# A change to a kernel

A Trainium2 kernel in Tile for eight cores. Each change is traced through the code before it is run; then its result is given, and at the end why.

## The inputs

From the reference program:

~~~python
D_MODEL = 4096
BATCH = 1
SEQ = 512
DEPTH = 1
N_MEM = 256
D_MIX = D_MODEL
HEAD_DIM = 128
ATT_WIDTH = D_MIX // 2
ATT_HEADS = ATT_WIDTH // HEAD_DIM
ATT_KV_HEADS = 4
KV_WIDTH = ATT_KV_HEADS * HEAD_DIM
WINDOW = 128
BLOCK = 128
ROPE_THETA = 500000.0
ROT_DIM = HEAD_DIM // 4
LRU_WIDTH = D_MIX // 4
LRU_BLOCKS = 8
LRU_BLOCK_DIM = LRU_WIDTH // LRU_BLOCKS
CONV_WIDTH = 4
CONV_PAD = (2, 1)
LRU_C = 8.0
MEM_HEADS = 4
MEM_WIDTH = D_MIX // 4
MEM_HEAD_DIM = MEM_WIDTH // MEM_HEADS
EPS = 1e-6
SPLIT_WIDTHS = [ATT_WIDTH, KV_WIDTH, KV_WIDTH, LRU_WIDTH, MEM_WIDTH, ATT_WIDTH, LRU_WIDTH, MEM_WIDTH]
IN_WIDTH = sum(SPLIT_WIDTHS)
kernel_name = "hymba_bidir_swa_rglru_memxattn"
_drawn_inputs = setup_float32
def setup_float32(seed: int = 0) -> dict:
    key = jax.random.key(0)
    ks = jax.random.split(key, 20)
    f32 = jnp.float32
    nrm = lambda k, shape, scale: jax.random.normal(k, shape, f32) * scale
    gain = lambda k, shape: 1.0 + 0.1 * jax.random.normal(k, shape, f32)
    u = jax.random.uniform(ks[11], (DEPTH, 2, LRU_WIDTH), f32, 0.9, 0.999)
    a0 = jnp.power(u, 1.0 / LRU_C)
    lam = jnp.log(a0) - jnp.log1p(-a0)
    return {
        "x": nrm(ks[0], (BATCH, SEQ, D_MODEL), 1.0),
        "mem": nrm(ks[1], (BATCH, N_MEM, D_MODEL), 1.0),
        "pre_norm_gain": gain(ks[2], (DEPTH, D_MODEL)),
        "w_in": nrm(ks[3], (DEPTH, D_MODEL, IN_WIDTH), D_MODEL ** -0.5),
        "att_sink": nrm(ks[4], (DEPTH, ATT_HEADS), 0.5),
        "conv_w": nrm(ks[5], (DEPTH, CONV_WIDTH, LRU_WIDTH), CONV_WIDTH ** -0.5),
        "conv_b": nrm(ks[6], (DEPTH, LRU_WIDTH), 0.02),
        "lru_w_a": nrm(ks[7], (DEPTH, 2, LRU_BLOCKS, LRU_BLOCK_DIM, LRU_BLOCK_DIM), LRU_BLOCK_DIM ** -0.5),
        "lru_b_a": nrm(ks[8], (DEPTH, 2, LRU_WIDTH), 0.02),
        "lru_w_x": nrm(ks[9], (DEPTH, 2, LRU_BLOCKS, LRU_BLOCK_DIM, LRU_BLOCK_DIM), LRU_BLOCK_DIM ** -0.5),
        "lru_b_x": nrm(ks[10], (DEPTH, 2, LRU_WIDTH), 0.02),
        "lru_lambda": lam,
        "mem_norm_gain": gain(ks[12], (DEPTH, D_MODEL)),
        "w_mem_kv": nrm(ks[13], (DEPTH, D_MODEL, 2 * MEM_WIDTH), D_MODEL ** -0.5),
        "att_out_gain": gain(ks[14], (DEPTH, ATT_WIDTH)),
        "lru_out_gain": gain(ks[15], (DEPTH, LRU_WIDTH)),
        "mem_out_gain": gain(ks[16], (DEPTH, MEM_WIDTH)),
        "w_out": nrm(ks[17], (DEPTH, D_MIX, D_MODEL), D_MIX ** -0.5),
        "post_norm_gain": gain(ks[18], (DEPTH, D_MODEL)),
    }
def setup_float32(seed=0):
    import zlib
    import numpy as np
    out = dict(_drawn_inputs(seed))
    spreads = {}
    factors = {'att_sink': 8.0, 'lru_b_a': 38.373, 'lru_b_x': 23.35}
    for name, (base, spread) in spreads.items():
        noise = np.random.default_rng([zlib.crc32(name.encode()), seed]).standard_normal(out[name].shape)
        drawn = base * np.exp(spread * noise) if base else spread * noise
        out[name] = __import__('jax').numpy.asarray(drawn.astype(out[name].dtype))
    for name, factor in factors.items():
        out[name] = (out[name] * factor).astype(out[name].dtype)
    return out
def setup_inputs():
    return {k: jnp.asarray(v).astype(jnp.bfloat16) for k, v in setup_float32(0).items()}
~~~

## The kernel

This version passes the check below.

~~~python
import numpy as np
from concourse import mybir, bass
AX = ("core_a", "core_b", "hbm")
ACT = mybir.ActivationFunctionType
OP = mybir.AluOpType
AXL = mybir.AxisListType
RING = 11
def input_shard_spec():
    return {
        "x": (None, None, AX),
        "mem": (None, None, AX),
        "pre_norm_gain": (None, AX),
        "mem_norm_gain": (None, AX),
        "att_sink": (None, AX),
        "conv_w": (None, None, AX),
        "conv_b": (None, AX),
        "lru_w_a": (None, None, AX, None, None),
        "lru_b_a": (None, None, AX),
        "lru_w_x": (None, None, AX, None, None),
        "lru_b_x": (None, None, AX),
        "lru_lambda": (None, None, AX),
        "att_out_gain": (None, AX),
        "lru_out_gain": (None, AX),
        "mem_out_gain": (None, AX),
        "w_out": (None, None, AX),
        "post_norm_gain": (None, AX),
    }
def _rope_tables():
    half = 16
    inv = np.power(np.float32(500000.0), -np.arange(half, dtype=np.float32) * 2.0 / 32)
    ang = np.arange(512, dtype=np.float32)[None, :] * inv[:, None]
    c, s = np.cos(ang), np.sin(ang)
    t = np.zeros((32, 2, 512), np.float32)
    t[:16, 0], t[16:, 0] = c, c
    t[:16, 1], t[16:, 1] = -s, s
    return t
def kernel(tc, ins, outs):
    nc = tc.nc
    bf = mybir.dt.bfloat16
    f32 = mybir.dt.float32
    out = outs[0]
    G8 = [list(range(8))]
    EPS = 1e-6
    pid = nc.partition_id()
    pair = (pid // 2) * 2
    w_in, w_kv, w_out = ins["w_in"], ins["w_mem_kv"], ins["w_out"]
    V, S, P, T = nc.vector, nc.scalar, nc.gpsimd, nc.tensor
    rope_d = nc.inline_tensor(_rope_tables(), name="rope_tab")
    E = mybir.EngineType
    SYNC = mybir.DependencyInfo(mybir.DependencyClass.Sync, mybir.DependencyReason.DATA)
    chain = []
    def paced(ins, depth):
        if len(chain) >= depth:
            tc.add_manual_dep(ins.ins, chain[-depth].ins.name, SYNC, reason="paced loads")
        chain.append(ins)
        return ins
    with (tc.sbuf_pool(name="sb", bufs=1) as sb, tc.psum_pool(name="pa", bufs=5) as pa, tc.psum_pool(name="pm", bufs=3) as pm,
          tc.manual_schedule(engines={E.PE, E.DVE, E.Activation, E.Pool, E.SP})):
        def acc():
            return pa.tile([128, 512], f32, name="acc", tag="acc")
        def mis(shape, dt=f32):
            return pm.tile(shape, dt, name="mis", tag="mis")
        def b2(shape, name):
            return sb.tile(shape, bf, name=name, tag="b2", bufs=5)
        def s4(shape, name):
            return sb.tile(shape, f32, name=name, tag="s4", bufs=5)
        def ring(shape, name):
            return sb.tile(shape, bf, name=name, tag="wring", bufs=RING)
        def wsrc(w, j, off, ncol):
            v = w[0, :, bass.ds(off, ncol)]
            return v.rearrange("(r j p) n -> j p r n", j=4, p=128)[j]
        def load256(w, name, j, off, depth=3):
            t = ring([128, 8, 256], f"{name}{j}")
            paced(nc.sync.dma_start(out=t[:], in_=wsrc(w, j, off, 256)), depth)
            return t
        def load128(tiles, name, j, off, depth=3):
            if j % 2 == 0:
                tiles.append(ring([128, 2, 8, 128], f"{name}{j}"))
            paced(nc.sync.dma_start(out=tiles[-1][:, j % 2], in_=wsrc(w_in, j, off, 128)), depth)
        gv = sb.tile([8, 128], bf, name="gv")
        S.dma_start(out=gv[0:4, :], in_=ins["pre_norm_gain"][0].rearrange("(a n) -> a n", n=128))
        S.dma_start(out=gv[4:8, :], in_=ins["mem_norm_gain"][0].rearrange("(a n) -> a n", n=128))
        xs = sb.tile([128, 4, 512], bf, name="xs")
        xsrc = ins["x"][0].rearrange("(r p) n -> p r n", p=128)
        for a in range(2):
            nc.sync.dma_start(out=xs[:, :, a * 256:(a + 1) * 256], in_=xsrc[:, :, a * 256:(a + 1) * 256])
        ms = b2([128, 2, 512], "ms")
        S.dma_start(out=ms[:], in_=ins["mem"][0].rearrange("(r p) n -> p r n", p=128))
        ident = sb.tile([128, 128], bf, name="ident")
        P.memset(ident[:], 0.0)
        P.affine_select(out=ident[:], in_=ident[:], compare_op=OP.not_equal, fill=1.0, base=0, pattern=[[-1, 128]], channel_multiplier=1)
        onesf = sb.tile([128, 128], f32, name="onesf")
        V.memset(onesf[:], 1.0)
        onesb = sb.tile([128, 1], bf, name="onesb")
        V.memset(onesb[:], 1.0)
        mhalf = sb.tile([128, 16], f32, name="mhalf")
        V.memset(mhalf[:], -0.5)
        ssx = sb.tile([128, 8], f32, name="ssx")
        V.memset(ssx[:], 0.0)
        xl = sb.tile([128, 516], f32, name="xl")
        V.memset(xl[:, 0:2], 0.0)
        V.memset(xl[:, 514:516], 0.0)
        identf = sb.tile([128, 128], f32, name="identf")
        V.tensor_copy(identf[:], ident[:])
        wq, wk, wx, wm = [], [], [], []
        wq.append(load256(w_in, "wq", 0, pid * 256))
        load128(wk, "wk", 0, pid * 64 + (pid % 2) * 448 + 2048)
        xTmt = [b2([128, 2, 512], f"xTm{j}") for j in range(2)]
        xTm = [xTmt[j // 2][:, j % 2, :] for j in range(4)]
        memTm = b2([128, 4, 256], "memTm")
        vps = mis([128, 32], bf)
        T.transpose(vps[:, 0:8], gv[:], ident[0:8, 0:8])
        gT = sb.tile([128, 8], f32, name="gT")
        V.tensor_copy(gT[:], vps[:, 0:8])
        for j in range(4):
            tp = mis([128, 512], bf)
            for r in range(4):
                T.transpose(tp[:, r * 128:(r + 1) * 128], xs[:, r, j * 128:(j + 1) * 128], ident[:])
            V.tensor_scalar(xTm[j], tp[:], gT[:, j:j + 1], None, OP.mult)
        for j2 in range(2):
            tp = mis([128, 2, 256], bf)
            for a in range(2):
                for r in range(2):
                    j = 2 * j2 + a
                    T.transpose(tp[:, a, r * 128:(r + 1) * 128], ms[:, r, j * 128:(j + 1) * 128], ident[:])
            for a in range(2):
                V.tensor_scalar(memTm[:, 2 * j2 + a, :], tp[:, a, :], gT[:, 4 + 2 * j2 + a:5 + 2 * j2 + a], None, OP.mult)
        junk = sb.tile([128, 512], bf, name="junk")
        for r in range(4):
            S.activation(junk[:], xs[:, r, :], ACT.Square, accum_out=ssx[:, r:r + 1])
        for r in range(2):
            S.activation(junk[:], ms[:, r, :], ACT.Square, accum_out=ssx[:, 4 + r:5 + r])
        xT = [sb.tile([128, 8, 512], bf, name=f"xT{j}", tag="xT", bufs=4) for j in range(4)]
        memT = sb.tile([128, 8, 4, 256], bf, name="memT", tag="m16")
        ssall = sb.tile([128, 8, 8], f32, name="ssall")
        kqall = sb.tile([128, 2, 8, 512], bf, name="kqall", tag="g16")
        mkvall = sb.tile([128, 16, 256], bf, name="mkvall")
        c1 = tc.collective(replica_groups=G8, shared_outs=[t[:] for t in xT] + [ssall[:], memT[:], kqall[:], mkvall[:]], sems=10)
        cc = c1.__enter__()
        def bcast(k, dst, src, paced_depth=None):
            inc = cc.remote_dma_broadcast_einops(dst, src, remote_sem=cc.sems[k], repeat="R p f -> S p R f")
            trig = cc.last_trigger
            cc.wait_inc(cc.sems[k], inc, acquire=[dst])
            if paced_depth is not None:
                paced(trig, paced_depth)
        bcast(0, xT[0][:], xTm[0], 99)
        wq.append(load256(w_in, "wq", 1, pid * 256))
        load128(wk, "wk", 1, pid * 64 + (pid % 2) * 448 + 2048)
        bcast(1, xT[1][:], xTm[1], 3)
        wq.append(load256(w_in, "wq", 2, pid * 256))
        bcast(4, ssall[:], ssx[:])
        load128(wk, "wk", 2, pid * 64 + (pid % 2) * 448 + 2048)
        bcast(2, xT[2][:], xTm[2], 3)
        wq.append(load256(w_in, "wq", 3, pid * 256))
        load128(wk, "wk", 3, pid * 64 + (pid % 2) * 448 + 2048)
        bcast(3, xT[3][:], xTm[3], 3)
        for j in range(4):
            load128(wx, "wx", j, pid * 128 + 3072)
        vec = sb.tile([16, 128], bf, name="vec")
        rows = {}
        n = 0
        for key, cnt in (("conv_w", 4), ("conv_b", 1), ("lru_b_a", 2), ("lru_b_x", 2), ("lru_lambda", 2),
                         ("att_out_gain", 2), ("lru_out_gain", 1), ("mem_out_gain", 1)):
            rows[key] = n
            src = ins[key]
            src = src[0] if len(src.shape) == 3 else src[0].rearrange("(a n) -> a n", n=128)
            S.dma_start(out=vec[n:n + cnt, :], in_=src)
            n += cnt
        nvec = n
        rope = sb.tile([32, 2, 512], f32, name="rope")
        S.dma_start(out=rope[:], in_=rope_d[:])
        lw = sb.tile([128, 4, 128], bf, name="lw")
        for d in range(2):
            S.dma_start(out=lw[:, d, :], in_=ins["lru_w_a"][0, d, 0])
            S.dma_start(out=lw[:, 2 + d, :], in_=ins["lru_w_x"][0, d, 0])
        sinkb = sb.tile([128, 2], bf, name="sinkb")
        S.dma_start(out=sinkb[:], in_=ins["att_sink"][0:1, :].to_broadcast([128, 2]))
        pgb = sb.tile([128, 512], bf, name="pgb")
        S.dma_start(out=pgb[:], in_=ins["post_norm_gain"][0:1, :].to_broadcast([128, 512]))
        mask = sb.tile([128, 384], f32, name="mask")
        P.memset(mask[:], 0.0)
        P.affine_select(out=mask[:], in_=mask[:], compare_op=OP.is_ge, fill=-1e30, base=0, pattern=[[1, 384]], channel_multiplier=-1)
        P.affine_select(out=mask[:], in_=mask[:], compare_op=OP.is_ge, fill=-1e30, base=256, pattern=[[-1, 384]], channel_multiplier=1)
        ps = [acc() for _ in range(3)]
        def phase_a(j, parts=(2, 0, 1)):
            for i in parts:
                for R in range(8):
                    lhs = wk[j // 2][:, j % 2, R, :] if i == 2 else wq[j][:, R, i * 128:(i + 1) * 128]
                    T.matmul(ps[i][:], lhs, xT[j][:, R, :], start=(j == 0 and R == 0), stop=(j == 3 and R == 7))
        def stream(lhs, src, dst, inserts=()):
            todo = dict(inserts)
            for n in range(32):
                if n in todo:
                    todo.pop(n)()
                j, R = divmod(n, 8)
                T.matmul(dst, lhs(j, R), src(j, R), start=(n == 0), stop=(n == 31))
            assert not todo, todo
        def xj(j, R):
            return xT[j][:, R, :]
        def stream_x(tiles, dst, inserts=()):
            stream(lambda j, R: tiles[j // 2][:, j % 2, R, :], xj, dst, inserts)
        phase_a(0)
        phase_a(1)
        vps = mis([128, 32], bf)
        T.transpose(vps[:, 0:nvec], vec[0:nvec, :], ident[0:nvec, 0:nvec])
        vecT = sb.tile([128, 16], f32, name="vecT")
        V.tensor_copy(vecT[:, 0:nvec], vps[:, 0:nvec])
        def col(key, i=0):
            return vecT[:, rows[key] + i:rows[key] + i + 1]
        ss6 = sb.tile([128, 8], f32, name="ss6")
        V.tensor_reduce(ss6[:], ssall[:].rearrange("p r c -> p c r"), AXL.X, OP.add)
        V.tensor_scalar(ss6[:], ss6[:], 1.0 / 4096, EPS, OP.mult, OP.add)
        rs6 = sb.tile([128, 8], f32, name="rs6")
        P.tensor_tensor(rs6[:], ss6[:], mhalf[:, 0:8], OP.pow)
        diag = s4([128, 6, 128], "diag")
        for r in range(6):
            V.tensor_scalar(diag[:, r, :], identf[:], rs6[:, r:r + 1], None, OP.mult)
        phase_a(2)
        rbc = sb.tile([128, 512], f32, name="rbc")
        rbm = sb.tile([128, 256], f32, name="rbm")
        bp = mis([128, 512])
        T.matmul(bp[:], onesf[:], diag[:, 0:4, :], start=True, stop=True)
        bp2 = mis([128, 512])
        T.matmul(bp2[:, 0:256], onesf[:], diag[:, 4:6, :], start=True, stop=True)
        S.copy(rbc[:], bp[:])
        S.copy(rbm[:], bp2[:, 0:256])
        lam = vecT[:, rows["lru_lambda"]:rows["lru_lambda"] + 2]
        sp = sb.tile([128, 8], f32, name="sp")
        V.tensor_scalar(sp[:, 0:2], lam, -1.0, None, OP.mult)
        V.tensor_tensor(sp[:, 2:4], lam, sp[:, 0:2], OP.min)
        S.activation(sp[:, 4:6], sp[:, 2:4], ACT.Exp)
        S.activation(sp[:, 6:8], sp[:, 4:6], ACT.Ln, bias=1.0)
        V.tensor_scalar(sp[:, 0:2], sp[:, 0:2], 0.0, None, OP.max)
        V.tensor_tensor(sp[:, 0:2], sp[:, 0:2], sp[:, 6:8], OP.add)
        Ap = sb.tile([128, 4], f32, name="Ap")
        V.tensor_scalar(Ap[:, 0:2], sp[:, 0:2], -4.0, None, OP.mult)
        V.tensor_scalar(Ap[:, 2:4], sp[:, 0:2], 4.0, None, OP.mult)
        hvec = sb.tile([128, 16], f32, name="hvec")
        V.tensor_scalar(hvec[:, 0:nvec], vecT[:, 0:nvec], 0.5, None, OP.mult)
        def hcol(key, i=0):
            return hvec[:, rows[key] + i:rows[key] + i + 1]
        sinkf = sb.tile([128, 2], f32, name="sinkf")
        V.tensor_copy(sinkf[:], sinkb[:])
        phase_a(3, (2,))
        kvq = b2([128, 2, 512], "kvq")
        V.tensor_tensor(kvq[:, 0, :], ps[2][:], rbc[:], OP.mult)
        bcast(5, kqall[:, 0], kvq[:, 0, :])
        for a in range(2):
            bcast(8 + a, memT[:, :, 2 * a:2 * a + 2, :].rearrange("p r j m -> p r (j m)"), memTm[:, 2 * a:2 * a + 2, :].rearrange("p j m -> p (j m)"))
        phase_a(3, (0, 1))
        for j in range(4):
            load128(wm, "wm", j, pid * 128 + 4096)
        wzl = []
        for j in range(4):
            load128(wzl, "wzl", j, pid * 128 + 7168)
        wmk = [load256(w_kv, "wmk", j, pid * 128 + (pid % 2) * 896) for j in range(4)]
        wza = [load256(w_in, "wza", j, pid * 256 + 5120) for j in range(4)]
        wzm = []
        for j in range(4):
            load128(wzm, "wzm", j, pid * 128 + 8192)
        wo = []
        for m in (4, 5, 0, 1, 2, 3, 6, 7):
            t = ring([128, 4, 512], f"wo{m}")
            paced(nc.sync.dma_start(out=t[:], in_=w_out[0, m * 512:(m + 1) * 512, :].rearrange("(a p) n -> p a n", p=128)), 3)
            wo.append((m, t))
        wo = dict(wo)
        qn = sb.tile([128, 2, 512], bf, name="qn")
        V.tensor_tensor(qn[:, 0, :], ps[0][:], rbc[:], OP.mult)
        V.tensor_tensor(qn[:, 1, :], ps[1][:], rbc[:], OP.mult)
        shuf = [(i + 16) % 32 for i in range(32)]
        def do_rope(t):
            sh = sb.tile([32, 512], bf, name="rsh")
            a = sb.tile([32, 512], bf, name="rt1")
            V.stream_shuffle(sh[:], t[0:32, :], shuf)
            V.tensor_tensor(a[:], t[0:32, :], rope[:, 0, :], OP.mult)
            V.tensor_tensor(sh[:], sh[:], rope[:, 1, :], OP.mult)
            V.tensor_tensor(t[0:32, :], a[:], sh[:], OP.add)
        do_rope(qn[:, 0, :])
        do_rope(qn[:, 1, :])
        xps = acc()
        stream_x(wx, xps[:])
        V.tensor_tensor(xl[:, 2:514], xps[:], rbc[:], OP.mult)
        kv = sb.tile([128, 2, 512], bf, name="kv")
        V.tensor_copy(kv[:], kqall[:, 0, bass.ds(pair, 2), :])
        kT = kv[:, 0, :]
        do_rope(kT)
        vsb = sb.tile([128, 4, 128], bf, name="vsb")
        def v_transp():
            vp = mis([128, 512], bf)
            for kb in range(4):
                T.transpose(vp[:, kb * 128:(kb + 1) * 128], kv[:, 1, kb * 128:(kb + 1) * 128], ident[:])
            S.copy(vsb[:], vp[:].rearrange("p (a b) -> p a b", a=4))
        mx = sb.tile([128, 8], f32, name="mx")
        nmx = sb.tile([128, 8], f32, name="nmx")
        es = sb.tile([128, 8], f32, name="es")
        dn = sb.tile([128, 8], f32, name="dn")
        rd = sb.tile([128, 8], f32, name="rd")
        yatt = sb.tile([128, 2, 512], bf, name="yatt")
        sq = sb.tile([128, 4, 512], bf, name="sq")
        scale = 128.0 ** -0.5
        smx, pns, pts, yps = {}, {}, {}, {}
        def span(i):
            klo, khi = max(0, i - 1) * 128, min(4, i + 2) * 128
            return klo, khi, khi - klo
        def score(h, i):
            u = h * 4 + i
            klo, khi, nk = span(i)
            mo = 128 if i == 0 else 0
            sps = mis([128, 512])
            T.matmul(sps[:, 0:nk], qn[:, h, i * 128:(i + 1) * 128], kT[:, klo:khi], start=True, stop=True)
            s_ = sb.tile([128, 384], f32, name="s_", bufs=4)
            V.tensor_tensor_reduce(s_[:, 0:nk], sps[:, 0:nk], mask[:, mo:mo + nk], scale, sinkf[:, h:h + 1], OP.add, OP.max, mx[:, u:u + 1])
            V.tensor_scalar(nmx[:, u:u + 1], mx[:, u:u + 1], -1.0, None, OP.mult)
            S.activation(s_[:, 0:nk], s_[:, 0:nk], ACT.Exp, bias=nmx[:, u:u + 1], accum_out=dn[:, u:u + 1])
            S.activation(es[:, u:u + 1], sinkf[:, h:h + 1], ACT.Exp, bias=nmx[:, u:u + 1])
            smx[u] = s_
        def norm_p(h):
            hs = slice(h * 4, h * 4 + 4)
            V.tensor_tensor(dn[:, hs], dn[:, hs], es[:, hs], OP.add)
            V.reciprocal(rd[:, hs], dn[:, hs])
            for i in range(4):
                nk, u = span(i)[2], h * 4 + i
                pn = sb.tile([128, 384], bf, name="pn", bufs=4)
                V.tensor_scalar(pn[:, 0:nk], smx[u][:, 0:nk], rd[:, u:u + 1], None, OP.mult)
                pns[u] = pn
        def transp_p(h, i):
            nk, u = span(i)[2], h * 4 + i
            ptp = mis([128, 384], bf)
            for b in range(nk // 128):
                T.transpose(ptp[:, b * 128:(b + 1) * 128], pns[u][:, b * 128:(b + 1) * 128], ident[:])
            pt = sb.tile([128, 384], bf, name="pt", bufs=4)
            S.copy(pt[:, 0:nk], ptp[:, 0:nk])
            pts[u] = pt
        def pv(h, i):
            if i == 0:
                yps[h] = acc()
            klo, khi, nk = span(i)
            for b in range(nk // 128):
                T.matmul(yps[h][:, i * 128:(i + 1) * 128], vsb[:, klo // 128 + b, :], pts[h * 4 + i][:, b * 128:(b + 1) * 128], start=(b == 0), stop=(b == nk // 128 - 1))
            if i == 3:
                V.tensor_copy(yatt[:, h, :], yps[h][:])
                S.activation(sq[:, h, :], yatt[:, h, :], ACT.Square)
        xc = sb.tile([128, 512], f32, name="xc")
        V.tensor_scalar(xc[:], xl[:, 0:512], col("conv_w", 0), col("conv_b"), OP.mult, OP.add)
        for i in range(1, 4):
            V.scalar_tensor_tensor(xc[:], xl[:, i:i + 512], col("conv_w", i), xc[:], OP.mult, OP.add)
        xcb = sb.tile([128, 512], bf, name="xcb")
        V.tensor_copy(xcb[:], xc[:])
        mps = acc()
        stream_x(wm, mps[:], {6: v_transp, 16: lambda: score(0, 0), 20: lambda: score(0, 1), 24: lambda: score(0, 2), 28: lambda: score(0, 3)})
        V.tensor_tensor(kvq[:, 1, :], mps[:], rbc[:], OP.mult)
        bcast(6, kqall[:, 1], kvq[:, 1, :])
        norm_p(0)
        zps_l = acc()
        tr = s4([128, 2, 512], "tr")
        ti = s4([128, 2, 512], "ti")
        la = s4([128, 2, 512], "la")
        lt = s4([128, 2, 512], "lt")
        def gate(d, k):
            g = mis([128, 512])
            T.matmul(g[:], lw[:, 2 * k + d, :], xcb[:], start=True, stop=True)
            S.activation((ti if k else tr)[:, d, :], g[:], ACT.Tanh, scale=0.5, bias=hcol("lru_b_x" if k else "lru_b_a", d))
        stream_x(wzl, zps_l[:], {1: lambda: gate(0, 0), 3: lambda: gate(1, 0), 5: lambda: gate(0, 1), 7: lambda: gate(1, 1),
                                 10: lambda: score(1, 0), 13: lambda: score(1, 1), 16: lambda: score(1, 2), 19: lambda: score(1, 3),
                                 22: lambda: transp_p(0, 0), 25: lambda: transp_p(0, 1), 28: lambda: transp_p(0, 2), 31: lambda: transp_p(0, 3)})
        norm_p(1)
        for d in range(2):
            S.activation(la[:, d, :], tr[:, d, :], ACT.Exp, scale=Ap[:, d:d + 1], bias=Ap[:, d:d + 1])
            S.activation(lt[:, d, :], tr[:, d, :], ACT.Tanh, scale=Ap[:, 2 + d:3 + d], bias=Ap[:, 2 + d:3 + d])
        def gate_evac(z, ysrc, hg, ydst):
            zz = s4([128, 2, 512], "zz")
            V.tensor_tensor(zz[:, 0, :], z, rbc[:], OP.mult)
            S.activation(zz[:, 1, :], zz[:, 0, :], ACT.Tanh, scale=0.5)
            V.scalar_tensor_tensor(zz[:, 0, :], zz[:, 1, :], 1.0, zz[:, 0, :], OP.add, OP.mult)
            V.scalar_tensor_tensor(ydst, ysrc, hg, zz[:, 0, :], OP.mult, OP.mult)
        mp = [acc(), acc()]
        mkv = b2([128, 2, 256], "mkv")
        def mem_proj(a, inserts):
            stream(lambda j, R: wmk[j][:, R, a * 128:(a + 1) * 128], lambda j, R: memT[:, R, j, :], mp[a][:, 0:256], inserts)
            V.tensor_tensor(mkv[:, a, :], mp[a][:, 0:256], rbm[:], OP.mult)
        def pv_head(h):
            for i in range(4):
                pv(h, i)
        mem_proj(0, {8: lambda: pv_head(0), 20: lambda: transp_p(1, 0), 24: lambda: transp_p(1, 1), 28: lambda: transp_p(1, 2)})
        V.tensor_tensor(tr[:], la[:], la[:], OP.mult)
        V.scalar_tensor_tensor(tr[:], tr[:], 1.0, lt[:], OP.add, OP.mult)
        S.activation(lt[:], tr[:], ACT.Sqrt, scale=0.25)
        for d in range(2):
            V.scalar_tensor_tensor(ti[:, d, :], ti[:, d, :], 1.0, xc[:], OP.add, OP.mult)
        V.tensor_tensor(ti[:], ti[:], lt[:], OP.mult)
        mem_proj(1, {0: lambda: transp_p(1, 3), 12: lambda: pv_head(1)})
        bcast(7, mkvall[:].rearrange("p (r a) f -> p r (a f)", a=2), mkv[:].rearrange("p a f -> p (a f)"))
        V.tensor_tensor_scan(tr[:, 0, :], la[:, 0, :], ti[:, 0, :], 0.0, OP.mult, OP.add)
        V.tensor_tensor_scan(tr[:, 1, ::-1], la[:, 1, ::-1], ti[:, 1, ::-1], 0.0, OP.mult, OP.add)
        ylru = sb.tile([128, 512], bf, name="ylru")
        V.tensor_tensor(ylru[:], tr[:, 0, :], tr[:, 1, :], OP.add)
        S.activation(sq[:, 2, :], ylru[:], ACT.Square)
        ygl = sb.tile([128, 512], bf, name="ygl")
        gate_evac(zps_l[:], ylru[:], hcol("lru_out_gain"), ygl[:])
        kq2 = sb.tile([128, 2, 512], bf, name="kq2")
        V.tensor_copy(kq2[:], kqall[:, 1, bass.ds(pair, 2), :])
        msel = sb.tile([128, 3, 256], bf, name="msel")
        V.tensor_copy(msel[:, 0:2, :], mkvall[:, bass.ds(pair * 2, 2), :])
        V.tensor_copy(msel[:, 2, :], mkvall[:, bass.ds(pair * 2 + 2 + pid % 2, 1), :])
        c1.__exit__(None, None, None)
        yLM = sb.tile([128, 2, 8, 512], bf, name="yLM", tag="m16")
        yL, yM = yLM[:, 0], yLM[:, 1]
        ssyall = sb.tile([128, 8, 12], f32, name="ssyall")
        yA = sb.tile([128, 2, 8, 512], bf, name="yA", tag="g16")
        c2 = tc.collective(replica_groups=G8, shared_outs=[yLM[:], yA[:], ssyall[:]], sems=5)
        cc = c2.__enter__()
        bcast(0, yL, ygl[:])
        mmx = sb.tile([128, 4], f32, name="mmx")
        mdn = sb.tile([128, 4], f32, name="mdn")
        vm = sb.tile([128, 256], bf, name="vm")
        msb, mpn, mpt = {}, {}, {}
        def vm_transp():
            vmp = mis([128, 256], bf)
            for b in range(2):
                T.transpose(vmp[:, b * 128:(b + 1) * 128], msel[:, 2, b * 128:(b + 1) * 128], ident[:])
            S.copy(vm[:], vmp[:])
        def mscore(r):
            sps = mis([128, 512])
            for t in range(2):
                T.matmul(sps[:, 0:256], kq2[:, t, r * 128:(r + 1) * 128], msel[:, t, :], start=(t == 0), stop=(t == 1))
            V.tensor_reduce(mmx[:, r:r + 1], sps[:, 0:256], AXL.X, OP.max)
            V.tensor_scalar(mmx[:, r:r + 1], mmx[:, r:r + 1], -1.0 / 16, None, OP.mult)
            s_ = sb.tile([128, 384], f32, name="s_", bufs=4)
            S.activation(s_[:, 0:256], sps[:, 0:256], ACT.Exp, scale=1.0 / 16, bias=mmx[:, r:r + 1], accum_out=mdn[:, r:r + 1])
            msb[r] = s_
        def mnorm():
            V.reciprocal(mdn[:], mdn[:])
            for r in range(4):
                pn = sb.tile([128, 384], bf, name="pn", bufs=4)
                V.tensor_scalar(pn[:, 0:256], msb[r][:, 0:256], mdn[:, r:r + 1], None, OP.mult)
                mpn[r] = pn
        def mtransp(r):
            ptp = mis([128, 384], bf)
            for b in range(2):
                T.transpose(ptp[:, b * 128:(b + 1) * 128], mpn[r][:, b * 128:(b + 1) * 128], ident[:])
            pt = sb.tile([128, 384], bf, name="pt", bufs=4)
            S.copy(pt[:, 0:256], ptp[:, 0:256])
            mpt[r] = pt
        yga = b2([128, 2, 512], "yga")
        za0 = acc()
        stream(lambda j, R: wza[j][:, R, 0:128], xj, za0[:])
        gate_evac(za0[:], yatt[:, 0, :], hcol("att_out_gain", 0), yga[:, 0, :])
        bcast(1, yA[:, 0], yga[:, 0, :])
        za1 = acc()
        ymem = sb.tile([128, 512], bf, name="ymem")
        def mem_pv():
            ymp = acc()
            for r in range(4):
                for b in range(2):
                    T.matmul(ymp[:, r * 128:(r + 1) * 128], vm[:, b * 128:(b + 1) * 128], mpt[r][:, b * 128:(b + 1) * 128], start=(b == 0), stop=(b == 1))
            V.tensor_copy(ymem[:], ymp[:])
            S.activation(sq[:, 3, :], ymem[:], ACT.Square)
        def last_score():
            mscore(3)
            mnorm()
        stream(lambda j, R: wza[j][:, R, 128:256], xj, za1[:],
               {0: lambda: (vm_transp(), mscore(0)), 4: lambda: mscore(1), 8: lambda: mscore(2), 12: last_score})
        gate_evac(za1[:], yatt[:, 1, :], hcol("att_out_gain", 1), yga[:, 1, :])
        bcast(2, yA[:, 1], yga[:, 1, :])
        zm = acc()
        stp_, ssy = {}, sb.tile([128, 12], f32, name="ssy")
        def stats():
            stp = mis([128, 12])
            for r in range(4):
                rsl = slice(r * 128, (r + 1) * 128)
                for t in range(2):
                    T.matmul(stp[:, r:r + 1], sq[:, t, rsl], onesb[:], start=(t == 0), stop=(t == 1))
                T.matmul(stp[:, 4 + r:5 + r], sq[:, 2, rsl], onesb[:], start=True, stop=True)
                T.matmul(stp[:, 8 + r:9 + r], sq[:, 3, rsl], onesb[:], start=True, stop=True)
            V.tensor_copy(ssy[:], stp[:])
            bcast(3, ssyall[:], ssy[:])
        stream_x(wzm, zm[:], {1: lambda: mtransp(0), 3: lambda: mtransp(1), 5: lambda: mtransp(2), 7: lambda: mtransp(3), 12: mem_pv, 24: stats})
        ygm = sb.tile([128, 512], bf, name="ygm")
        gate_evac(zm[:], ymem[:], hcol("mem_out_gain"), ygm[:])
        bcast(4, yM, ygm[:])
        ry = sb.tile([128, 12], f32, name="ry")
        V.tensor_reduce(ry[:], ssyall[:].rearrange("p r c -> p c r"), AXL.X, OP.add)
        V.tensor_scalar(ry[:, 0:4], ry[:, 0:4], 1.0 / 2048, EPS, OP.mult, OP.add)
        V.tensor_scalar(ry[:, 4:12], ry[:, 4:12], 1.0 / 1024, EPS, OP.mult, OP.add)
        P.tensor_tensor(ry[:], ry[:], mhalf[:, 0:12], OP.pow)
        c2.__exit__(None, None, None)
        ot = [s4([128, 2, 512], f"o{r}") for r in range(2)]
        o = [ot[r // 2][:, r % 2, :] for r in range(4)]
        oss = sb.tile([128, 4], f32, name="oss")
        ossall = [sb.tile([128, 8, 1], f32, name=f"ossall{r}") for r in range(4)]
        osum = sb.tile([128, 4], f32, name="osum")
        fa = [sb.tile([128, 8, 512], bf, name=f"fa{r}", tag="xT", bufs=4) for r in range(4)]
        c3 = tc.collective(replica_groups=G8, shared_outs=[t[:] for t in fa + ossall], sems=8)
        cc = c3.__enter__()
        def grp_l(r):
            a = acc()
            for R in range(8):
                T.matmul(a[:], yL[:, R, r * 128:(r + 1) * 128], wo[4 + R // 4][:, R % 4, :], start=(R == 0), stop=(R == 7))
            S.activation(o[r], a[:], ACT.Copy, scale=ry[:, 4 + r:5 + r])
        def grp_a(r):
            a = acc()
            for t in range(2):
                for R in range(8):
                    k = 2 * R + t
                    T.matmul(a[:], yA[:, t, R, r * 128:(r + 1) * 128], wo[k // 4][:, k % 4, :], start=(R == 0 and t == 0), stop=(R == 7 and t == 1))
            V.scalar_tensor_tensor(o[r], a[:], ry[:, r:r + 1], o[r], OP.mult, OP.add)
        def grp_m(r):
            a = acc()
            for R in range(8):
                T.matmul(a[:], yM[:, R, r * 128:(r + 1) * 128], wo[6 + R // 4][:, R % 4, :], start=(R == 0), stop=(R == 7))
            V.scalar_tensor_tensor(o[r], a[:], ry[:, 8 + r:9 + r], o[r], OP.mult, OP.add)
        def finish(r):
            S.activation(junk[:], o[r], ACT.Square, accum_out=oss[:, r:r + 1])
            bcast(r, ossall[r][:], oss[:, r:r + 1])
            V.tensor_tensor(o[r], o[r], pgb[:], OP.mult)
            V.tensor_reduce(osum[:, r:r + 1], ossall[r][:].rearrange("p r c -> p c r"), AXL.X, OP.add)
            V.tensor_scalar(osum[:, r:r + 1], osum[:, r:r + 1], 1.0 / 4096, EPS, OP.mult, OP.add)
            P.tensor_tensor(osum[:, r:r + 1], osum[:, r:r + 1], mhalf[:, 0:1], OP.pow)
            f = sb.tile([128, 512], bf, name="f", bufs=2)
            V.scalar_tensor_tensor(f[:], o[r], osum[:, r:r + 1], xs[:, r, :], OP.mult, OP.add)
            bcast(4 + r, fa[r][:], f[:])
            nc.sync.dma_start(out=out[0, r * 128:(r + 1) * 128, :].rearrange("p (r n) -> p r n", r=8), in_=fa[r][:])
        for r in range(2):
            grp_l(r)
            grp_a(r)
        for r in range(2):
            grp_m(r)
            finish(r)
        for r in range(2, 4):
            grp_l(r)
            grp_a(r)
            grp_m(r)
            finish(r)
        c3.__exit__(None, None, None)
~~~

## The check

Each version is built for the chip and then run in the instruction-level simulator with its race detector on. The run must end, and the outputs must be finite and agree with the reference within bounds. A version can fail by a data race, a semaphore race, a deadlock, NaN or inf, wrong values, a read of memory that it has not written, or a refusal by the build. The simulator fills memory that was never written with NaN and refuses most reads of bytes that still belong to an earlier tile. Tile gives a tile its slot at its first write; tiles of one tag take their slots in the order in which the code first writes them, while other ready work may be reordered; a deadlock over slots is found when the kernel is built.

## Change 1, to the kernel above

~~~diff
--- before.py
+++ after.py
@@ -1,5 +1,6 @@
 import numpy as np
 from concourse import mybir, bass
+from concourse.libnrt import PhysicalAddress, get_dma_mask_from_physical, logical_to_physical_core_id
 AX = ("core_a", "core_b", "hbm")
 ACT = mybir.ActivationFunctionType
 OP = mybir.AluOpType
@@ -518,7 +519,18 @@
             P.tensor_tensor(osum[:, r:r + 1], osum[:, r:r + 1], mhalf[:, 0:1], OP.pow)
             f = sb.tile([128, 512], bf, name="f", bufs=2)
             V.scalar_tensor_tensor(f[:], o[r], osum[:, r:r + 1], xs[:, r, :], OP.mult, OP.add)
-            bcast(4 + r, fa[r][:], f[:])
+            for arm in tc.SwitchCoreId([E.Pool], n=128):
+                me = arm.logical % 8
+                phys = logical_to_physical_core_id(arm.logical - me, arm.node_id_4) % 128
+                pa_ = PhysicalAddress.from_phys(phys, node_id=arm.node_id_4)
+                mask = get_dma_mask_from_physical(int(arm) % 128, phys)
+                cc.remote_dma(fa[r][:, me, :], f[:], remote_sem=cc.sems[4 + r], pid=pa_.pnc, routing_id=pa_.rid, dma_engine_mask=mask)
+                if me == 0:
+                    n_in = 0
+                    for k in range(8):
+                        src = logical_to_physical_core_id(arm.logical + k, arm.node_id_4) % 128
+                        n_in += bin(get_dma_mask_from_physical(src, phys)).count("1")
+                    cc.wait_inc(cc.sems[4 + r], n_in, acquire=[fa[r][:]])
             nc.sync.dma_start(out=out[0, r * 128:(r + 1) * 128, :].rearrange("p (r n) -> p r n", r=8), in_=fa[r][:])
         for r in range(2):
             grp_l(r)
~~~

### Trace

1. The diff, hunk by hunk.
   - Import hunk: three new names, `PhysicalAddress`, `get_dma_mask_from_physical` and `logical_to_physical_core_id`. No buffer is touched.
   - `finish` hunk: `bcast(4 + r, fa[r][:], f[:])` is removed. A `tc.SwitchCoreId([E.Pool], n=128)` loop replaces it. Its arms touch `fa[r]` (tag `xT`, 4 slots, [128, 8, 512] bf16), `f` (2 slots) and `cc.sems[4 + r]`. The following `nc.sync.dma_start(out=out[...], in_=fa[r][:])` is unchanged.

2. What the removed line did. `bcast` did two things on every core. It sent the source into all peers with `repeat="R p f -> S p R f"`, and it then ran `cc.wait_inc(cc.sems[k], inc, acquire=[dst])`. Each core therefore received eight [128, 512] blocks in `fa[r]`, and each core waited for them. Both the eight arrivals and the per-core wait go away with it, so each needs a replacement.

3. Destination of the new send. `me = arm.logical % 8`, and `phys` is computed from `arm.logical - me`.
   - Logical 0: me = 0, target logical 0.
   - Logical 3: me = 3, target logical 0.
   - Logical 7: me = 7, target logical 0.
   - For a second group of eight, logical 13: me = 5, target logical 8.

   The target is always the group's first core. The written slice is `fa[r][:, me, :]`, so the eight senders fill columns 0 to 7 of that core's tile, 512 elements each. The slices are disjoint and together cover the 4096 columns. No two senders meet in the same bytes.

4. Is the layout on core 0 the one the output wants? The old repeat placed rank R at index R of the middle dimension. The new code places rank me at index me. The output view is `"p (r n) -> p r n", r=8`, so index me lands in columns me*512 to me*512+511. This agrees with the shards: `w_out` and `post_norm_gain` are split along their last dimension over the eight cores. Core 0's values come out as before.

5. Does core 0 wait for the right count? Under `me == 0`, `n_in` sums `bin(mask).count("1")` over k = 0..7, with `src` the physical id of `arm.logical + k`. The senders use `get_dma_mask_from_physical(int(arm) % 128, phys)`. If `int(arm)` is the physical id, sender and receiver compute the same mask for each pair, and the sum equals the increments when each engine in a mask posts one. The helper's body and the remote increment rule are not printed; nothing printed contradicts the count. In DMA, the Trainium skill states that each participating engine's increment is strongly ordered after that engine's data, so the full sum means that all bytes have landed. Only one stream uses each `sems[4 + r]`; r = 0..3 gives indices 4 to 7, within `sems=8`. The `ossall` broadcasts use 0 to 3. No other increment can fill the count.

6. Could a remote write reach core 0's slot too early? `fa` takes the `xT` slots, whose last reads are the matmuls of `stream_x(wzm, zm[:], ...)`. `fa` is still in `shared_outs` of `c3`, exactly the set the collective was opened with. In addition, a sender reaches its `fa` send only after computing `osum`, and that needs `ossall[r]` from all eight cores, core 0 included. Core 0 sends `oss` only after forming `o[r]`, which comes from `ry`, `yL`, `yA` and `yM`; `yM` needs core 0's own `ygm`, and that follows `zm`. Core 0's last matmul read of `xT` therefore precedes every send into it. This suspicion closes on the chain `zm` -> `ygm` -> `bcast(4, yM, ...)` -> `o[r]` -> `oss`.

7. Reuse of `f`. It has two slots over four trips; trip r = 2 rewrites the slot of r = 0. The remote send reads `f[:]` as a named operand, so the reader is visible to Tile. How its local completion is recorded inside an arm is not printed, so nothing is concluded from it. All operands are SBUF tiles, bf16 on both sides, legal for a DMA.

8. Now cores 1 to 7. Which instruction writes their `fa[r]`? Every arm's send targets `arm.logical - me`, with remainder 0 modulo 8. For core 3, arms 0 to 7 send to core 0 and none to core 3. The only other mention of `fa[r]` as a destination is the removed `bcast`. No local instruction writes it either. On cores 1 to 7, zero of the 8*512 columns are ever written.

9. Do those cores skip the read? The output DMA stands after the `for arm` loop, outside `if me == 0`:
   `nc.sync.dma_start(out=out[0, r * 128:(r + 1) * 128, :]..., in_=fa[r][:])`.
   No core condition surrounds it. Core 3 at r = 0 issues it over all 128 partitions and 4096 columns of `fa[0]`. The arm executed on core 3 contains no `wait_inc` and no `acquire`.

10. What do those bytes hold? `fa` is allocated with `tag="xT", bufs=4`, the same tag and count as `xT[0..3]`. All four slots were filled by the first collective with the normalised-input transposes. On cores 1 to 7 they still carry `xT` data: no write under the name `fa` claimed them. The simulator refuses it. If it were tolerated, the `out` on those cores would be transposed input, not the result.

11. Could it be harmless because only core 0's output is compared? The output-gathering rule is not printed, and the change is shaped as if core 0's copy were the only one wanted. That would excuse wrong values on cores 1 to 7, but not the read itself, which all eight cores execute in the simulator. A pass needs both the comparison and the ownership test to ignore seven cores.

12. Hang or race? Cores 1 to 7 have no new wait. Core 0's wait depends on sends that each core issues after the `ossall` exchange, and the sends wait for nothing from core 0's output DMA. No cycle appears. On cores 1 to 7 the stray read has no concurrent writer of `fa`, so no race arises there. On core 0 the acquire on `fa[r][:]` precedes the read.

13. Weighing. Core 0's path looks sound in layout, count and slot order. The unguarded output DMA on seven cores reads `fa[r]` with no writer, on every schedule and first at r = 0. The forecast is a refused read of stale or unwritten bytes. The residual doubt is whether the check looks at those cores at all.

Verdict before the run: it reads memory that it has not written, or goes out of bounds (chance of passing: 17 in 100).

### Result

The version read memory that it had not written, or went out of bounds.

~~~text
concourse.bass_interp.WorkerFailure: Worker process crashed during simulation: 2 (exit code 1), 4 (exit code 1), 5 (exit code 1), 6 (exit code 1), 7 (exit code 1), 8 (exit code 1)
Worker 2 raised RuntimeError: Attempt to read data for sbuf tensor fa0_1099 (id: 162) accessed memory that's potentially conflicting with
- xT0_194 (line 134, id: 23)
(The other workers' errors are in this exception's `raised`, and on stderr.)
~~~

## Trying a fix

Step 9 names the fault: the unguarded output DMA. In the message, fa0_1099 is `fa[0]`, and xT0_194 is the earlier tile whose `xT` slot it takes. The repair confines the DMA to cores that receive, so it belongs beside `wait_inc` under `me == 0`, for every r.

~~~diff
--- before.py
+++ after.py
@@ -532,5 +532,5 @@
                         n_in += bin(get_dma_mask_from_physical(src, phys)).count("1")
                     cc.wait_inc(cc.sems[4 + r], n_in, acquire=[fa[r][:]])
-            nc.sync.dma_start(out=out[0, r * 128:(r + 1) * 128, :].rearrange("p (r n) -> p r n", r=8), in_=fa[r][:])
+                    P.dma_start(out=out[0, r * 128:(r + 1) * 128, :].rearrange("p (r n) -> p r n", r=8), in_=fa[r][:])
         for r in range(2):
             grp_l(r)
~~~

Only the first core now reads `fa[r]`, inside the arm that announces `n_in`, so the read waits for all eight blocks. The DMA moves to Pool because the switch covers Pool alone; peers' sends need nothing that Pool issues after this wait, so no cycle forms. The main risk is that the check compares `out` on the other seven cores, which now stays unwritten. The mask count and a plain DMA inside an arm are also untried. Chance of passing: 60 in 100.

The patched version passed the check.

The run confirms that the guarded read is accepted, and that the comparison passes without `out` from the other seven cores; the patched version was not run on a chip. The patch cures the fault and keeps the gather. It changes one order: on the receiving core the output DMA waits for `n_in` on Pool, ahead of the next trip's Pool work, where the sync queue waited before. The try said too widely that peers' sends need nothing that Pool issues after this wait. That holds for the sends that `n_in` counts; the peers' `f` sends of the next trip need the receiving core's next `ossall` send, which Pool issues after it. No counted send needs it, so there is still no cycle.

## Why change 1 failed

The simulator's rule decides the case: it refuses most reads of bytes that still belong to an earlier tile, this output DMA's included. A `cc.wait_inc` in one arm, as it is called here, only declares a count, and the join pads the other arms up to it, so a later read is released there with no data delivered. Before the change `bcast(4 + r, fa[r][:], f[:])` filled `fa[r]` on every core.

On a chip the unrepaired seven cores would store old `xT` data into their own `out`, while the `me == 0` core stores the gathered result. Whether those seven outputs matter is not settled by the code.

The trace in hindsight. The forecast before the first run was right, by the right cause; steps 8 to 10 decided it.

Step 10 is false in "normalised-input transposes": `xT` holds x transposed and scaled by `gT`; the `rbc` factor comes later.

Step 12 is false in "Cores 1 to 7 have no new wait": the output DMA after the join waits there for the padded total, the largest over the arms. Its finding of no cycle stands, because the join supplies the padding.

Step 5 rested on an unprinted mask helper and increment rule, and step 7 on unprinted local completion. The patched version keeps both, so the simulator accepts them. Its pass without output from seven cores also answers step 11: the comparison does not need them, though the ownership test still runs there.

To carry over. When a broadcast is narrowed to a gather on one core, check every later read of the destination on the cores that no longer receive. A `wait_inc` in one arm, padded at the join, releases such a read without delivering data.
